# A change to a kernel

A Trainium2 kernel in raw Bass. Each change is traced through the code before it is run; then its result is given, and at the end why.

## The inputs

From the reference program:

~~~python
D_MODEL = 1024
BATCH = 1
SEQ = 512
DEPTH = 1
D_MIX = D_MODEL
D_A = D_MIX // 2
D_B = D_MIX - D_A
HEAD_A = 64
G_A = D_A // HEAD_A
HEAD_B = 64
H_B = D_B // HEAD_B
CHUNK = 128
DECAY_RANK = 64
ICLR_RANK = 64
LN_EPS = 1e-5
GN_EPS = 64e-5
ALPHA = (2 * DEPTH) ** 0.25
BETA = (8 * DEPTH) ** -0.25
N_COLS_A = 3 * D_A
N_COLS_B = 4 * D_B + DECAY_RANK + ICLR_RANK
N_COLS = N_COLS_A + N_COLS_B
DEPTH_2 = 2
N_MIXERS = 2
N_MLA = (DEPTH_2 + 1) // 2
N_HGRN = DEPTH_2 // 2
MLA_HEADS = 8
MLA_Q_LORA = 512
MLA_KV_LORA = 256
MLA_NOPE = 128
MLA_ROPE = 64
MLA_V = 128
ROPE_BASE = 10000.0
ATTN_BLOCK = 128
HGRN_HEADS = 8
HGRN_DK = D_MODEL // HGRN_HEADS
HGRN_DV = D_MODEL // HGRN_HEADS
HGRN_CHUNK = 32
D_FF = 4 * D_MODEL
EPS = 1e-6
_drawn_inputs = setup_inputs
def setup_inputs(seed=0):
    out = dict(first_inputs(seed))
    for name, value in second_inputs(seed + 1).items():
        if name != "x":
            out[name + "_2"] = value
    return out
def setup_inputs(seed=0):
    import zlib
    import numpy as np
    out = dict(_drawn_inputs(seed))
    spreads = {}
    factors = {'ln_v_g': 7.281,
     'ln_v_b': 28.845,
     'gn_g': 4.516,
     'gn_b': 3.895,
     'hgrn_lb_logits_2': 8.0,
     'b_spatial': 3.641}
    for name, (base, spread) in spreads.items():
        noise = np.random.default_rng([zlib.crc32(name.encode()), seed]).standard_normal(out[name].shape)
        drawn = base * np.exp(spread * noise) if base else spread * noise
        out[name] = __import__('jax').numpy.asarray(drawn.astype(out[name].dtype))
    for name, factor in factors.items():
        out[name] = (out[name] * factor).astype(out[name].dtype)
    return out
~~~

## The kernel

This version passes the check below. Parts that the changes do not touch are left out, as marked.

~~~python
from contextlib import ExitStack
import numpy as np
import concourse.bass as bass
from concourse import mybir
F32 = mybir.dt.float32
F32R = mybir.dt.float32r
I32 = mybir.dt.int32
ALU = mybir.AluOpType
ACT = mybir.ActivationFunctionType
AX = mybir.AxisListType.X
P = 128
def block_kernel(nc, x, c, w_ada, b_ada, w_in, mu_b, ln_v_g, ln_v_b, w_spatial, b_spatial, w0, w_up, a0, a_up,
# ... lines 13 to 15 left out
    T, D = x.shape[1], x.shape[2]
    KT = D // P
    TT = T // P
# ... lines 19 to 27 left out
    NOPE, ROPE = 128, 64
    QL = mla_q_norm.shape[1] // P
    KVL = mla_kv_norm.shape[1] // P
# ... lines 31 to 36 left out
    with ctx:
# ... lines 38 to 40 left out
        def at(name, kb, shape, dt=F32):
            placed[name] = nc.alloc_sbuf_tensor_at(name, shape, dt, offset=base + int(kb * 1024))
            return placed[name]
# ... lines 44 to 48 left out
        XH = at("resid", 24, [P, KT, T])
        AH = at("act_high", 40, [P, KT, T], F32R)
        AL = at("act_low", 56, [P, KT, T], F32R)
        M = at("mix_out", 72, [P, KT, T])
        HH = at("hid_high", 88, [P, KT, T], F32R)
        HL = at("hid_low", 104, [P, KT, T], F32R)
        TMP = [at(f"tmp{n}", 120 + 2 * n, [P, T]) for n in range(6)]
        R1 = at("rstd_a", 132, [P, T])
        R2 = at("rstd_b", 134, [P, T])
        SQA = at("sum_sq", 136, [P, T])
        ONES = at("ones", 138, [P, P])
        IDENT = at("ident", 138.5, [P, P])
        BONES = at("head_ones", 139, [P, P])
        COL = at("cols", 139.5, [P, 192])
        MOD = at("mod", 140.25, [P, 24])
        SMALL = at("small", 140.375, [P, 96])
        CST = at("consts", 140.75, [P, 8])
# ... lines 66 to 73 left out
        U = at("u_act", 141, [P, JA, T])
# ... lines 75 to 84 left out
        CS = at("decay_sum", 149, [P, JA, T])
# ... lines 86 to 102 left out
        S = at("state", 113.25, [P, JA, CH])
# ... lines 104 to 128 left out
        R3 = at("rstd_kv", 187, [P, T])
        SQK = at("sum_sq_kv", 189, [P, T])
# ... lines 131 to 138 left out
        SIN = at("sin", 197, [ROPE, T])
        ANG = at("angle", 199, [ROPE, T])
# ... lines 141 to 171 left out
        LBS = at("hg_bounds", 204.5, [P, 3 * HEADS])
        LBH = at("hg_bound", 204.75, [P, 2])
        LNSQ = at("ln_squares", 88, [P, KT, T])
        BON = at("bonus", 120, [P, JA, T])
        SQP = at("sq_prep", 120, [P, JA, T])
# ... lines 177 to 183 stand in the diff
        PRES = at("pre_scales", 140.59375, [P, TT])
        PB = [ctx.enter_context(nc.psum_tensor(f"bank{n}", [P, 512], F32)) for n in range(8)]
        rows, col_of = [], {}
        for name, src, n in (("gains", norm_gains.rearrange("l a (k p) -> (l a k) p", p=P), 8 * KT),
                             ("b_ada", b_ada.rearrange("(k p) -> k p", p=P), 3 * KT),
# ... lines 189 to 200 left out
                             ("kv_norm", mla_kv_norm.rearrange("l (k p) -> (l k) p", p=P), KVL),
# ... lines 202 to 207 left out
            rows.append((name, src, n))
# ... lines 209 to 215 left out
        O0 = B0 + 4 * JA + 1
# ... lines 217 to 256 left out
        free = {n: sem("free_" + n) for n in ("a", "b", "o", "mi", "h", "mo", "f0", "g", "go", "f1")}
# ... lines 258 to 277 left out
        ln_sq, ln_sub = sem("ln_sq"), sem("ln_sub")
        ln_pe, ln_dve, ln_act = sem("ln_pe"), sem("ln_dve"), sem("ln_act")
        nm_dve, nm_pe, nm_act, nm_sq = sem("nm_dve"), sem("nm_pe"), sem("nm_act"), sem("nm_sq")
        rp_ang, rp_sin = sem("rp_ang"), sem("rp_sin")
# ... lines 282 to 287 left out
        mx_out, resid_ready = sem("mx_out"), sem("resid_ready")
        m_relu, m_hid, m_hidlo = sem("m_relu"), sem("m_hid"), sem("m_hidlo")
        nm_dev, pre_sq, gained = sem("nm_dev"), sem("pre_sq"), sem("gained")
# ... lines 291 to 296 left out
        hf_sum, hf_stat, hf_dev, hf_diag, hf_rep = (sem("hf_" + n) for n in ("sum", "stat", "dev", "diag", "rep"))
# ... lines 298 to 300 left out
        def mla_pipeline(engine, step):
# ... lines 302 to 305 left out
            step(HEADS - 1, 1, HEADS - 2, 0, last=True)
            step(None, None, HEADS - 1, 1)
        def add_tile_squares(engine, use, src=M):
            for k in range(1, KT):
                engine.wait_ge(pre_sq, use * KT + k + 1)
                engine.tensor_tensor(SQA[:, :], (src[:, 0, :] if k == 1 else SQA[:, :]), src[:, k, :], ALU.add)
# ... lines 312 to 319 stand in the diff
        RQ, RQS, RQN = (SMALL[:, 32 + TT * n:32 + TT * (n + 1)] for n in range(3))
        DECAY_BANK, RATE_BANK, SPREAD_BANK, BONUS_BANK = (6, 7, 2, 3), (4, 5, 6, 7), (3, 4, 5, 6), (7, 2, 3, 4)
        LOWR, KEYS, RECV, VALS, GATE = 4 * JA, JA, 0, 2 * JA, 3 * JA
        MIXES = [LOWR] + [first + j for first in (KEYS, RECV, VALS, GATE) for j in range(JA)]
        def following(k):
# ... lines 325 to 345 left out
        def _(sp):
# ... lines 347 to 354 left out
            def load(c0, src, r=0, kt=8, m=P):
                if c0 >= 2:
                    sp.wait_ge(w_lo, c0 - 1 + r)
                sp.dma_start(WR[:, c0 % 2, 0:kt, 0:m], src).then_inc(w_loaded[c0 % 2], 16)
# ... lines 359 to 402 left out
        def _(gp):
# ... lines 404 to 427 left out
            for name, src, n in rows:
                if name:
                    t, r = divmod(at_row, P)
                    gp.dma_start(ROWS[r:r + n, t, :], src).then_inc(par_loaded, 16)
# ... lines 432 to 580 left out
        def _(pe):
            def job(c0, r, fr, n, kt=8, m=P, hi=AH, lo=AL, k0=0, token_major=False, ready=None, bank=None):
                s = c0 % 2
                bank = bank or PB[s]
# ... lines 585 to 827 left out
            def half_job(c, c0, bank, h, hi, lo, passes, hooks=None, k0=0, k1=KT, first=None, last=None):
                wh, wl = weights(c, c0)
                for k in range(k0, k1):
                    if first is not None:
                        pe.wait_ge(first[0], first[1] + k + 1)
# ... lines 833 to 873 left out
            def head(b, c0, fr, f0, n_act):
# ... lines 875 to 883 left out
                for i in range(2):
                    half_job(c1 + i, c0, head_bank(c1, i), 0, AH, AL, lo_pass, first=ready(act_lo, 0), last=AL,
# ... lines 886 to 888 left out
                half_job(c1 + 2, c0, head_bank(c1, 2), 0, AH, AL, all_passes, last=AL)
                for k in range(KT):
                    for i in range(3):
                        half_job(c1 + i, c0, head_bank(c1, i), 1, AH, AL, hi_passes, k0=k, k1=k + 1,
                                 first=ready(act_hi, 1) if i == 0 else None)
                for i in range(3):
                    half_job(c1 + i, c0, head_bank(c1, i), 1, AH, AL, lo_pass, last=AL,
                             first=ready(act_lo, 1) if i == 0 else None).then_inc(job_done, 1)
# ... lines 897 to 908 left out
            two_jobs(O0, free["o"], "out")
            for k in range(2, PILOT + 1):
                job(O0 + k, 0, free["o"], k + 1)
            pe.wait_ge(ln_dve, 1)
# ... lines 913 to 936 stand in the diff
                pe.wait_ge(nm_dve, norms[0])
                pe.matmul(PB[bank][:, :], ONES[:, :], src[:, :], start=True, stop=True).then_inc(nm_pe, 1)
            def column_sum():
                norms[0] += 1
                pe.wait_ge(nm_dve, norms[0])
                for t in range(TT):
                    mm = pe.matmul(PB[2][:, t:t + 1], SQA[:, t * P:(t + 1) * P], ONES[:, 0:1], start=True, stop=True)
                mm.then_inc(nm_pe, 1)
            two_jobs(I0, free["mi"], "mla")
            norm_sum()
            for j in range(2, QL + KVL):
                job(I0 + j, 0, free["mi"], 2 if j < 4 else j - 1, bank=LAT_BANK[j])
                if j == 2:
                    norm_sum(SQK, 3)
            job(H0 - 1, 0, free["mi"], QL + KVL + 1, m=ROPE)
            column_sum()
            pe.wait_ge(const_pool, 2)
            def step(n, sn, o, so, last=False):
# ... lines 955 to 961 left out
                def turn(q):
                    pe.wait_ge(h_pn, o * TT + q + 1)
                    for b in range(q + 1):
                        mm = pe.transpose(PB[4 + q % 2][:, b * P:(b + 1) * P], PRB[q][:, b * P:(b + 1) * P],
                                          IDENT[:, :])
# ... lines 967 to 1001 left out
                if o is None:
                    pe.wait_ge(cq_lo, QL + KVL)
# ... lines 1004 to 1066 left out
            def hgrn(n, o, second=False):
# ... lines 1068 to 1123 left out
                if o is not None:
                    pe.wait_ge(g_sq, o + 1)
                    pe.matmul(PB[7][:, :], ONES[:, :], OSQ[:, :], start=True, stop=True).then_inc(g_ss, 1)
# ... lines 1127 to 1150 left out
            def turn_out(h, k0, k1):
                for k in range(k0, k1):
                    pe.wait_ge(resid_ready, (2 * 3 + h + 1) * KT + k + 1)
# ... lines 1154 to 1169 left out
        def _(act):
# ... lines 1171 to 1174 left out
            def high(c0, r=0, kt=8, m=P):
                act.wait_ge(w_loaded[c0 % 2], (c0 // 2 + 1) * 16 + r * 8)
                if c0 >= 2:
                    act.wait_ge(job_done, c0 - 1 + r)
                act.activation(WH[:, c0 % 2, 0:kt, 0:m], WR[:, c0 % 2, 0:kt, 0:m], ACT.Copy).then_inc(w_hi, 1)
            for k in range(KT):
                act.wait_ge(x_turned, k + 1)
                act.activation(XH[:, k, :], PB[k % 6][:, :], ACT.Copy).then_inc(x_read, 1)
# ... lines 1183 to 1187 left out
            for k in range(KT):
                act.activation(AH[:, k, :], XH[:, k, :], ACT.Identity, scale=MOD[:, KT + k:KT + k + 1],
                               bias=MOD[:, k:k + 1]).then_inc(act_hi, 1)
# ... lines 1191 to 1216 left out
            def shifted(n):
# ... lines 1218 to 1220 left out
                act.activation(PR[:, n % 2, 1:T + 1], PB[(B0 + n) % 2][:, :], ACT.Copy).then_inc(p_copied, 1)
                act.drain()
                act.sem_inc(free["b"], 1)
            for n in range(4 * JA + 1):
# ... lines 1225 to 1237 left out
                elif n == 8:
# ... lines 1239 to 1243 left out
                    act.activation(HST[:, :], PB[2][0:NH, :], ACT.Sqrt, bias=CST[0:NH, 1:2]).then_inc(hs_sd, 1)
# ... lines 1245 to 1254 left out
            def step(k1, s1, k2, s2, k3, s3):
                if k1 is not None:
# ... lines 1257 to 1267 left out
                    act.activation(X1T[:, :, :].rearrange(flat), PB[2][:, 0:JA * CH], ACT.Copy).then_inc(pw_act, 1)
# ... lines 1269 to 1275 left out
                if k1 is not None:
                    act.wait_ge(mv_done, k1 + 1)
                    act.activation(ZS[s1][:, :, :].rearrange(flat), PB[0][:, 0:JA * CH], ACT.Copy).then_inc(mv_read, 1)
                if k1 is not None:
                    act.wait_ge(pw_pe, k1 * 4 + 2)
                    act.activation(X1T[:, :, :].rearrange(flat), PB[2][:, 0:JA * CH], ACT.Copy).then_inc(pw_act, 1)
                if k2 is not None:
                    act.wait_ge(in_pe, k2 * 4 + 3)
                    act.activation(F2[:, :, :].rearrange(flat), PB[5][:, 0:JA * CH], ACT.Copy).then_inc(in_act, 1)
                if k3 is not None:
                    act.wait_ge(s_new, k3 + 2)
                    act.activation(YT[:, :, bass.ds(k3 * CH, CH)],
                                   PB[7][:, 0:JA * CH].rearrange("p (j t) -> p j t", j=JA), ACT.Copy)\
                        .then_inc(y_read, 1)
                if k1 is not None:
                    act.wait_ge(pw_pe, k1 * 4 + 3)
                    act.activation(X1T[:, :, :].rearrange(flat), PB[2][:, 0:JA * CH], ACT.Copy).then_inc(pw_act, 1)
# ... lines 1293 to 1297 left out
            act.activation(HST[:, :], PB[6][0:NH, :], ACT.Sqrt, scale=1.0 / HB, bias=CST[0:NH, 2:3])\
                .then_inc(hs_sd, 1)
            high(O0 + 1)
            act.wait_ge(hs_rs, 2)
            for k in range(KT):
                if k >= JA:
                    act.wait_ge(ob_ready, k - JA + 1)
                src = U[:, k, :] if k < JA else CS[:, k - JA, :]
                act.activation(AH[:, k, :], src, ACT.Copy).then_inc(act_hi, 1)
            act.wait_ge(act_lo, 8 * (USE["out"] + 1))
# ... lines 1308 to 1331 stand in the diff
                    squares[0] += 1
                    if ready is not None:
# ... lines 1334 to 1344 stand in the diff
                    act.activation(AH[:, k, :], M[:, k, :], ACT.Identity, scale=GLN[:, k:k + 1],
                                   bias=BLN[:, k:k + 1]).then_inc(act_hi, 1)
                    act.activation(LNSQ[:, k, :], M[:, k, :], ACT.Identity, scale=GLN[:, k:k + 1],
                                   bias=BLN[:, k:k + 1]).then_inc(gained, 1)
                for k in range(KT):
                    act.wait_ge(act_lo, KT * USE["mla"] + k + 1)
                    act.activation(LNSQ[:, k, :], M[:, k, :], ACT.Square, scale=col("ln_g", k), bias=col("ln_b", k))\
# ... lines 1352 to 1360 stand in the diff
            def square_latent(j):
                squares_of(CQ[:, LAT[j]:LAT[j] + 1, :], 1, free["mi"], 3 + j)
            square_latent(0)
            high(I0 + 3)
# ... lines 1365 to 1371 stand in the diff
                act.wait_ge(cq_hi, k + 1)
                latent_high(QL + k)
            latent_high(0)
            latent_high(1)
            high(I0 + 6)
            act.wait_ge(rp_ang, 2)
            act.activation(COS[:, :], ANG[:, :], ACT.Sin).then_inc(rp_sin, 1)
            square_latent(4)
            latent_high(2)
            high(H0, kt=QL)
            square_latent(5)
            latent_high(3)
            high(H0 + 1, kt=QL, m=ROPE)
            norms[0] += 1
            act.wait_ge(nm_pe, norms[0])
            act.activation(RQ, PB[2][:, 0:TT], ACT.Sqrt, scale=1.0 / (QL * P), bias=CST[:, 3:4]).then_inc(nm_dev, 1)
            act.sem_inc(h_q, 1)
            def step(n, sn, o, so, last=False):
                def exponentials(q):
                    w = (q + 1) * P
                    act.wait_ge(h_mx, o * TT + q + 1)
                    act.activation(PRB[q][:, 0:w], PB[SBANK[q]][:, 0:w], ACT.Exp, scale=RQS[:, q:q + 1],
                                   bias=SMALL[:, 8 + q:9 + q], accum_out=SMALL[:, 16 + q:17 + q])
                    act.drain()
                    act.sem_inc(h_exp, 1)
                def turned(q):
                    act.wait_ge(h_pt, o * TT + q + 1)
                    act.activation(PT[:, q % 2, 0:q + 1, :].rearrange("p b s -> p (b s)"),
                                   PB[4 + q % 2][:, 0:(q + 1) * P], ACT.Copy).then_inc(h_ptr, 1)
                if n is None:
                    high(V0 + 1)
# ... lines 1403 to 1408 left out
                if n is not None:
                    act.wait_ge(job_done, n * 4 + H0 + 1)
                    act.activation(QN[sn][:, :], PB[H0 % 2][:, :], ACT.Copy).then_inc(h_q, 1)
# ... lines 1412 to 1420 left out
                if n is not None:
                    act.wait_ge(job_done, n * 4 + H0 + 3)
                    act.activation(KN[sn][:, :], PB[H0 % 2][:, :], ACT.Copy).then_inc(h_q, 1)
# ... lines 1424 to 1435 left out
            def high_x(c, c0, done=None):
# ... lines 1437 to 1439 left out
                act.activation(weights(c, c0)[0][:, :, :], WR[:, c % 2, :, :], ACT.Copy).then_inc(w_hi, 1)
            outs = [0]
            def square_out(k, cols, bank=None):
# ... lines 1443 to 1445 left out
                act.wait_ge(nm_sq, squares[0] + (0 if bank is None else 1))
                dst = TMP[(squares[0] - 1) % 2] if bank is None else bank
                act.activation(dst[:, cols], M[:, k, cols], ACT.Square).then_inc(nm_act, 1)
            def boundary(b, c0, gains, scaled=False, prefetched=True):
                whole = slice(0, T)
                last = gains is None
                def dev(h):
# ... lines 1453 to 1456 left out
                    else:
                        for t in range(h * HALF_T, (h + 1) * HALF_T):
                            act.activation(DEVC[:, t:t + 1], PB[2][:, t:t + 1], ACT.Sqrt, scale=PRES[:, t:t + 1],
                                           bias=CST[:, 3:4])
                    act.drain()
                    act.sem_inc(hf_dev, 1)
                def spread(h, k0, k1):
                    if last:
                        return
                    for k in range(k0, k1):
                        act.wait_ge(resid_ready, (2 * b + h + 1) * KT + k + 1)
# ... lines 1468 to 1503 left out
                for k in range(KT):
                    act.wait_ge(act_lo, (USE[b] + 1) * KT + k + 1)
                    act.activation(M[:, k, :], XH[:, k, :], ACT.Square).then_inc(pre_sq, 1)
            boundary(0, V0, (0, 2))
            def mlp(l, j0):
                act.sem_inc(f_up[l], 2)
                def up(q, first=False):
                    if first:
# ... lines 1512 to 1517 left out
                        high(j0 + 6)
                        hidden(0, 2, 1)
                    with act.Fori(KT // 2 - 1 if first else 0, KT // 2) as i:
                        for s in range(2):
                            high(j0 + 1 + s, q * 2 * KT + i * 2)
                            hidden(q, i, s)
                def hidden(q, i, s, bank=None):
                    act.wait_ge(job_done, j0 + 1 + s + q * 2 * KT + i * 2)
                    act.wait_ge(m_hid, l * NQ * KT + q * KT + i * 2 + s + 1)
                    act.activation(TMP[2 + s][:, :], (bank if bank is not None else PB[(j0 + s) % 2])[:, :], ACT.Relu)
# ... lines 1528 to 1530 left out
                    act.activation(HH[:, bass.ds(i * 2 + s, 1), :],
                                   TMP[2 + s][:, :].rearrange("p (a t) -> p a t", a=1), ACT.Square)\
                        .then_inc(m_relu, 1)
                def down(q):
                    with act.Fori(0, KT // 2) as i:
                        for s in range(2):
                            high(j0 + KT + 1 + s, q * 2 * KT + i * 2)
                up(0, first=True)
                down(0)
                norms[0] += 1
                if l == 0:
                    act.wait_ge(lb_diff, 1)
                    act.activation(LBS[:, HEADS:3 * HEADS], LBS[:, HEADS:3 * HEADS], ACT.Exp).then_inc(lb_exp, 1)
                with act.Fori(1, NQ - 1) as q:
                    up(q)
                    down(q)
                up(NQ - 1)
# ... lines 1548 to 1554 stand in the diff
                else:
                    act.wait_ge(g_sc, o + 1)
                    act.activation(KDT[:, :, :].rearrange("p t d -> p (t d)"), PB[3][:, :], ACT.Copy)\
                        .then_inc(g_kt, 1)
                if n is not None:
                    act.wait_ge(free["g"], n * 4 + 3)
                    act.activation(FG[:, :], TG[2][:, :], ACT.Sigmoid).then_inc(g_sig, 1)
                    if o is not None:
                        high(G0 + 2, n * 4)
                    act.wait_ge(g_f, n + 1)
                    act.activation(TG[2][:, :], FG[:, :], ACT.Ln).then_inc(g_ln, 1)
                    if o is not None:
                        high(G0 + 3, n * 4)
                    act.wait_ge(free["g"], n * 4 + 4)
                    act.activation(QG[:, :], TG[1][:, :], ACT.Silu).then_inc(g_sig, 1)
                if o is not None:
# ... lines 1571 to 1573 left out
                    act.activation(OG[:, :], PB[6][:, :], ACT.Copy)
                    act.activation(OSQ[:, :], PB[6][:, :], ACT.Square)
                    act.drain()
                    act.sem_inc(g_sq, 1)
                if n is not None:
                    act.wait_ge(g_diff, n + 1)
                    act.activation(QREL[:, :], LREL[:, :], ACT.Exp)
                    act.activation(KREL[:, :], LREL[:, :], ACT.Exp, scale=-1.0)
                    act.activation(KDEC[:, :], TG[0][:, :], ACT.Exp)
                    act.activation(QDEC[:, :], BG[:, :], ACT.Exp)
                    act.activation(EBL[:, :], BG[:, :].rearrange("p (c t) -> p c t", t=HC)[:, :, HC - 1], ACT.Exp)
# ... lines 1585 to 1588 left out
                if o is not None:
# ... lines 1590 to 1592 left out
                    act.activation(OSD[:, :], OSD[:, :], ACT.Exp, scale=-0.5).then_inc(g_sd, 1)
# ... lines 1594 to 1619 left out
        def _(dve):
            def bc(ap, n):
                return ap.unsqueeze(2).broadcast_to([ap.shape[0], ap.shape[1], n])
            def bc1(ap, n):
                return ap.unsqueeze(1).broadcast_to([ap.shape[0], n, ap.shape[1]])
            def tt(out_, a, b, op):
                return dve.tensor_tensor(out_, a, b, op)
            def stt(out_, a, sc, b, op0, op1):
                return dve.scalar_tensor_tensor(out=out_, in0=a, scalar=sc, in1=b, op0=op0, op1=op1)
            def after(signal, n=1):
                dve.drain()
                dve.sem_inc(signal, n)
            MUL, ADD, SUB = ALU.mult, ALU.add, ALU.subtract
# ... lines 1633 to 1659 left out
            for k in range(KT):
# ... lines 1661 to 1664 left out
                tt(AL[:, k, :], t[:, :], AH[:, k, :].bitcast(F32), SUB).then_inc(act_lo, 1)
# ... lines 1666 to 1696 left out
            dve.tensor_reduce(SMALL[:, 32:64], VSQ[:, :, :], AX, ADD).then_inc(v_ms, 1)
# ... lines 1698 to 1713 left out
            tt(vt, vt, bc1(LVB[:, :], TT), ADD).then_inc(v_ready, 1)
# ... lines 1715 to 1718 left out
            for j in range(JA):
                dve.wait_ge(sp_done, j + 1)
                t = TMP[4 + j % 2]
                tt(t[:, :].rearrange("p (c t) -> p c t", c=TT), PB[2 + j][:, :].rearrange("p (c t) -> p c t", c=TT),
                   bc1(BSP[:, j, :], TT), ADD).then_inc(oa_ready, 1)
# ... lines 1724 to 1737 left out
            tt(SIG[:, :, :], CS[:, :, :], SIG[:, :, :], SUB).then_inc(decay_ready, 1)
# ... lines 1739 to 1779 left out
            def copied(dst, bank, signal):
                dve.tensor_copy(dst[:, :, :].rearrange(flat), PB[bank][:, 0:JA * CH]).then_inc(signal, 1)
# ... lines 1782 to 1853 left out
            dve.wait_ge(job_done, O0)
# ... lines 1855 to 1864 left out
            after(gn_dve)
            dve.wait_ge(hs_sd, 2)
            dve.reciprocal(HST[:, :], HST[:, :])
            after(hs_rs)
            def low_out(k):
                src = U[:, k, :] if k < JA else CS[:, k - JA, :]
                dve.wait_ge(act_hi, 8 * USE["out"] + k + 1)
                tt(AL[:, k, :], src, AH[:, k, :].bitcast(F32), SUB).then_inc(act_lo, 1)
# ... lines 1873 to 1875 left out
            for j in range(JA):
# ... lines 1877 to 1887 left out
                tt(CS[:, j, :], KKN[:, j, :], G_[:, j, :], MUL)
                after(ob_ready)
            low_out(2 * JA - 1)
            def out_tile(k):
                dve.wait_ge(job_done, O0 + k + 1)
# ... lines 1893 to 1900 stand in the diff
                dve.drain()
            tt(GLN, col("ln_g", 0, KT), gain(0, 0, 0, KT), MUL)
# ... lines 1903 to 1913 stand in the diff
            dve.tensor_scalar(ANG[:, :], ANG[:, :], FC[:, 0:1], None, MUL)
            dve.drain()
            dve.tensor_scalar(ANGK[:, :], ANG[:, :], float(1 / (2 * np.pi)), None, MUL)
            dve.drain()
            dve.tensor_copy(SIN[:, :], ANGK[:, :])
# ... lines 1919 to 1921 left out
            hi2 = float(np.frombuffer((np.frombuffer(np.float32(hi2).tobytes(), np.uint32) & np.uint32(0xFFFFF000))
                                      .tobytes(), np.float32)[0])
            for part in (hi1, hi2, float(2 * np.pi - hi1 - hi2)):
                stt(ANG[:, :], SIN[:, :], -part, ANG[:, :], MUL, ADD)
# ... lines 1926 to 1979 stand in the diff
                inner = HALF_T * P
                def evict(k, cols, bank):
                    outs[0] += 1
                    if adding:
                        tt(M[:, k, cols], bank[:, cols], M[:, k, cols], ADD)
                    else:
                        dve.tensor_copy(M[:, k, cols], bank[:, cols])
# ... lines 1987 to 1989 left out
                def add_square(cols, first=False, bank=None):
                    squares[0] += 1
                    dve.wait_ge(nm_act, squares[0])
                    t = TMP[(squares[0] - 1) % 2] if bank is None else bank
                    if first:
                        dve.tensor_copy(SQA[:, cols], t[:, cols]).then_inc(nm_sq, 1)
                    else:
                        tt(SQA[:, cols], t[:, cols], SQA[:, cols], ADD).then_inc(nm_sq, 1)
                    dve.drain()
                def rstd(h):
# ... lines 2000 to 2003 left out
                    dve.reciprocal(RSTDC[:, ts], DEVC[:, ts])
# ... lines 2005 to 2012 left out
                def residual(h, k0, k1):
                    for k in range(k0, k1 + 1):
# ... lines 2015 to 2020 left out
                        if k > k0:
                            dve.sem_inc(resid_ready, 1)
                for k in range(WHOLE):
                    dve.wait_ge(job_done, c0 + k + 1)
                    evict(k, whole, PB[(c0 + k) % 2])
                    if k:
                        add_square(whole, first=(k == 1))
                for k in range(WHOLE, KT):
                    dve.wait_ge(half_done, SPLIT * b + k - WHOLE + 1)
                    evict(k, HALF[0], tail_bank(c0, k, 0))
                    if k == WHOLE:
                        add_square(whole)
                    if k < KT - 1:
                        add_square(HALF[0], bank=PB[5])
# ... lines 2035 to 2041 left out
                add_square(HALF[1], bank=PB[5])
                dve.wait_ge(job_done, c0 + KT - 1)
                evict(KT - 2, HALF[1], tail_bank(c0, KT - 2, 1))
                add_square(HALF[1], bank=PB[5])
# ... lines 2046 to 2050 left out
            def rope(dst, src, a, b):
                hf = ROPE // 2
                tt(a[0:ROPE, :], src, COS[:, :], MUL)
                tt(b[0:hf, :], src[hf:ROPE, :], SIN[hf:ROPE, :], MUL)
                tt(b[hf:ROPE, :], src[0:hf, :], SIN[0:hf, :], MUL)
                dve.drain()
# ... lines 2057 to 2063 stand in the diff
                t, total = TMP[(squares[0] - 1) % 2], (SQK if j < KVL else SQA)
                if j in (0, KVL):
                    dve.tensor_copy(total[:, :], t[:, :]).then_inc(nm_sq, 1)
                else:
                    tt(total[:, :], total[:, :], t[:, :], ADD).then_inc(nm_sq, 1)
                dve.drain()
                if j in (KVL - 1, QL + KVL - 1):
                    dve.sem_inc(nm_dve, 1)
            def latent(j):
                dve.wait_ge(job_done, I0 + j + 1)
                tt(CQ[:, LAT[j], :], LAT_BANK[j][:, :], R1[:, :], MUL)
                dve.drain()
                dve.sem_inc(free["mi"], 1)
            def latent_low(j):
                k = LAT[j]
                dve.wait_ge(cqh_ready, j + 1)
                stt(CQL[:, k, :], CQ[:, k, :], col("q_norm", k) if k < QL else col("kv_norm", k - QL),
                    CQH[:, k, :].bitcast(F32), MUL, SUB).then_inc(cq_lo, 1)
# ... lines 2082 to 2088 left out
            dve.wait_ge(rp_sin, 1)
            dve.tensor_scalar(ANG[:, :], ANG[:, :], float(np.pi / 2), None, ADD)
            dve.drain()
            dve.tensor_scalar(COS[:, :], ANG[:, :], float(np.pi), float(-2 * np.pi), ALU.is_gt, MUL)
            dve.drain()
            tt(ANG[:, :], ANG[:, :], COS[:, :], ADD)
            dve.drain()
            dve.tensor_scalar(ANG[:, :], ANG[:, :], -3.1415925, 3.1415925, ALU.max, ALU.min)
# ... lines 2097 to 2103 stand in the diff
            latent_square(3)
            for j in range(4):
                latent_low(j)
            for k in range(3, 5):
                residual(k)
# ... lines 2109 to 2114 left out
            dve.tensor_scalar(SIN[ROPE // 2:ROPE, :], SIN[ROPE // 2:ROPE, :], -1.0, None, MUL)
            latent_square(5)
            latent_low(5)
            dve.wait_ge(rp_sin, 2)
            dve.wait_ge(job_done, H0)
            tt(TMP[2][0:ROPE, :], PB[(H0 - 1) % 2][0:ROPE, :], R1[0:ROPE, :], MUL)
            dve.drain()
            rope(KR[:, :], TMP[2][0:ROPE, :], TMP[4], TMP[5])
            after(kr_ready)
            devs[0] += 1
            dve.wait_ge(nm_dev, devs[0])
            dve.reciprocal(RQ, RQ)
# ... lines 2127 to 2131 left out
            def step(n, sn, o, so, last=False):
                def row_max(q):
# ... lines 2134 to 2140 left out
                    tt(SMALL[:, 8 + q:9 + q], SMALL[:, q:q + 1], RQN[:, q:q + 1], MUL).then_inc(h_mx, 1)
# ... lines 2142 to 2193 left out
            def mlp(l, j0):
# ... lines 2195 to 2197 left out
                def up(q):
                    with dve.Fori(0, KT // 2) as i:
                        for s in range(2):
# ... lines 2201 to 2205 left out
                            tt(HL[:, bass.ds(i * 2 + s, 1), :], TMP[4 + s][:, :].rearrange("p (a t) -> p a t", a=1),
                               HH[:, bass.ds(i * 2 + s, 1), :].bitcast(F32), SUB).then_inc(m_hidlo, 1)
                def down(q, first):
                    with dve.Fori(0, KT // 2) as i:
                        for s in range(2):
                            dve.wait_ge(job_done, q * 2 * KT + i * 2 + j0 + KT + s + 1)
                            m = M[:, bass.ds(i * 2 + s, 1), :]
                            ps = PB[(j0 + s) % 2][:, :].rearrange("p (a t) -> p a t", a=1)
                            if first:
# ... lines 2215 to 2222 left out
                dve.tensor_scalar(PREC[:, :], PB[2][:, TT:2 * TT], 1.0 / D, 1e-6, MUL, ADD)
                dve.drain()
                dve.reciprocal(PREC[:, :], PREC[:, :])
                dve.drain()
                stt(PRES[:, :], PREC[:, :], 1.0 / D, PREC[:, :], MUL, MUL)
# ... lines 2228 to 2231 left out
                    up(q)
                    down(q, False)
                up(NQ - 1)
                if l == 0:
                    dve.sem_inc(free["g"], 2)
# ... lines 2237 to 2243 stand in the diff
                    dve.wait_ge(job_done, n * 4 + G0 + j + 1)
                    bank = head_bank(G0, j) if o is None else PB[4] if second and j == 0 else PB[(G0 + j) % 2]
                    tt(dst[:, :], bank[:, :], R1[:, :], MUL).then_inc(free["g"], 1)
                if o is not None:
                    dve.wait_ge(const_pool, 3)
# ... lines 2249 to 2251 left out
                if n is not None:
# ... lines 2253 to 2262 left out
                    after(g_f)
                    dve.tensor_scalar(KG[:, :], FG[:, :], -1.0, 1.0, MUL, ADD)
                if o is not None:
# ... lines 2266 to 2268 left out
                    for k in range(T // HC - 1):
# ... lines 2270 to 2272 left out
                        else:
                            stt(ST[:, k + 1, :], ST[:, k, :], EBL[:, k:k + 1], ps, MUL, ADD).then_inc(g_st, 1)
# ... lines 2275 to 2302 left out
            def low_of_output(o):
                dve.wait_ge(act_hi, o + 8 * USE["hgrn_o"] + 1)
                tt(HL[:, bass.ds(o, 1), :], OG[:, :].rearrange("p (a t) -> p a t", a=1),
                   HH[:, bass.ds(o, 1), :].bitcast(F32), SUB).then_inc(act_lo, 1)
# ... lines 2307 to 2338 left out
~~~

## The check

Each version is built for the chip and then run in the instruction-level simulator with its race detector on. The run must end, and the outputs must be finite and agree with the reference within bounds. A version can fail by a data race, a semaphore race, a deadlock, NaN or inf, wrong values, a read of memory that it has not written, or a refusal by the build. The simulator fills memory that was never written with NaN and refuses most reads of bytes that still belong to an earlier tile.

## Change 1, to the kernel above

~~~diff
--- before.py
+++ after.py
@@ -177,7 +177,6 @@
         FC = at("inv_freq_sb", 205, [ROPE, 1])
         OTOK = at("out_tok", 88, [P, TT, D])
         DIAG = at("rstd_diag", 134, [P, TT, P])
-        DIAGM = at("mean_diag", 132, [P, TT, P])
         DEVC = at("dev_cols", 140.5, [P, TT])
         RSTDC = at("rstd_cols", 140.53125, [P, TT])
         PREC = at("pre_cols", 140.5625, [P, TT])
@@ -312,8 +311,7 @@
                 engine.drain()
             engine.sem_inc(nm_dve, 1)
         SBANK = (2, 3, 7, 2)
-        PILOT = KT // 2
-        LNM, LNV, LNR, LNMR = (SMALL[:, 44 + TT * n:44 + TT * (n + 1)] for n in range(4))
+        PILOT = 2
         GLN, BLN = MOD[:, 0:KT], MOD[:, KT:2 * KT]
         LAT_BANK = (PB[1], PB[0], PB[4], PB[5], PB[1], PB[0])
         LAT = [QL + k for k in range(KVL)] + list(range(QL))
@@ -913,24 +911,13 @@
             pe.matmul(PB[2][:, :], ONES[:, :], SQA[:, :], start=True, stop=True).then_inc(ln_pe, 1)
             for k in range(PILOT + 1, KT):
                 job(O0 + k, 0, free["o"], k + 1)
-            def columns(c, src, first=False, last=False):
-                for t in range(TT):
-                    mm = pe.matmul(PB[5][:, c + t:c + t + 1], src[:, t * P:(t + 1) * P], ONES[:, 0:1],
-                                   start=first and t == 0, stop=last and t == TT - 1)
-                return mm
             pe.wait_ge(ln_dve, 2)
-            columns(0, SQA, first=True)
-            columns(TT, SQK)
-            for k in (KT - 2, KT - 1):
-                pe.wait_ge(ln_sub, k + 1)
-                columns(0, M[:, k, :])
-                pe.wait_ge(ln_sq, k + 1)
-                mm = columns(TT, LNSQ[:, k, :], last=k == KT - 1)
-            mm.then_inc(ln_pe, 1)
-            for n, diag in ((3, DIAG), (4, DIAGM)):
-                pe.wait_ge(ln_dve, n + 1)
-                pe.matmul(PB[n][:, :], ONES[:, :], diag[:, :, :].rearrange("p t s -> p (t s)"), start=True, stop=True)\
-                    .then_inc(ln_pe, 1)
+            pe.matmul(PB[3][:, :], ONES[:, :], SQA[:, :], start=True, stop=False)
+            pe.matmul(PB[4][:, :], ONES[:, :], SQK[:, :], start=True, stop=False)
+            pe.wait_ge(free["o"], KT + 2)
+            pe.matmul(PB[3][:, :], ONES[:, :], M[:, KT - 1, :], start=False, stop=True).then_inc(ln_pe, 1)
+            pe.wait_ge(ln_sq, KT)
+            pe.matmul(PB[4][:, :], ONES[:, :], LNSQ[:, KT - 1, :], start=False, stop=True).then_inc(ln_pe, 1)
             norms = [0]
             def norm_sum(src=SQA, bank=2):
                 norms[0] += 1
@@ -1308,24 +1295,33 @@
             act.dma_start(PIX[:, :], positions[0].partition_broadcast(ROPE)).then_inc(pos_loaded, 16)
             act.dma_start(FC[:, :], inv_freq).then_inc(pos_loaded, 16)
             def square_centred(k):
-                act.wait_ge(ln_sub, k + 1)
+                if k <= PILOT:
+                    act.wait_ge(ln_sub, k + 1)
+                else:
+                    act.wait_ge(free["o"], k + 3)
                 act.activation(LNSQ[:, k, :], M[:, k, :], ACT.Square).then_inc(ln_sq, 1)
-            for k in range(2, KT - 1):
+            for k in range(2, 6):
                 high(O0 + k)
-            act.wait_ge(ln_pe, 1)
-            act.activation(R2[:, :], PB[2][:, :], ACT.Copy, scale=1.0 / (PILOT * P)).then_inc(ln_act, 1)
             for k in range(3):
                 square_centred(k)
-            high(O0 + KT - 1)
-            for k in range(3, 6):
-                square_centred(k)
+            high(O0 + 6)
+            square_centred(3)
+            high(O0 + 7)
+            act.wait_ge(rp_ang, 1)
+            act.activation(SIN[:, :], ANG[:, :], ACT.Sin).then_inc(rp_sin, 1)
+            square_centred(4)
+            act.activation(SMALL[:, 44:44 + TT], CST[:, 3:4].broadcast_to([P, TT]), ACT.Ln)
+            square_centred(5)
             high(I0)
-            square_centred(KT - 2)
+            square_centred(6)
             high(I0 + 1)
-            act.activation(LNV, CST[:, 3:4].broadcast_to([P, TT]), ACT.Sqrt)
             square_centred(KT - 1)
+            act.wait_ge(ln_pe, 2)
+            act.activation(R1[:, :], PB[3][:, :], ACT.Square, scale=1.0 / D).then_inc(ln_act, 1)
             act.wait_ge(ln_dve, 3)
-            act.activation(LNV, LNV, ACT.Sqrt, bias=CST[:, 0:1]).then_inc(ln_act, 1)
+            act.activation(R2[:, :], R2[:, :], ACT.Ln, bias=CST[:, 0:1])
+            act.drain()
+            act.activation(PB[5][:, :], R2[:, :], ACT.Exp, scale=-0.5).then_inc(ln_act, 1)
             norms, squares = [0], [0]
             def squares_of(src, n, ready, first):
                 for k in range(n):
@@ -1334,11 +1330,12 @@
                         act.wait_ge(ready, first + k)
                     act.wait_ge(nm_sq, squares[0])
                     act.activation(TMP[(squares[0] - 1) % 2][:, :], src[:, k, :], ACT.Square).then_inc(nm_act, 1)
-            def deviation(n, eps=3, dst=R2, bank=2):
+            def rstd_of(n, dst, bank, eps=3):
                 norms[0] += 1
                 act.wait_ge(nm_pe, norms[0])
-                act.activation(dst[:, :], PB[bank][:, :], ACT.Sqrt, scale=1.0 / n, bias=CST[:, eps:eps + 1])\
-                    .then_inc(nm_dev, 1)
+                act.activation(dst[:, :], PB[bank][:, :], ACT.Ln, scale=1.0 / n, bias=CST[:, eps:eps + 1])
+                act.drain()
+                act.activation(dst[:, :], dst[:, :], ACT.Exp, scale=-0.5).then_inc(nm_dev, 1)
             def pre_norm_of_mla():
                 for k in range(KT):
                     act.wait_ge(resid_ready, k + 1)
@@ -1352,9 +1349,7 @@
                         .then_inc(pre_sq, 1)
             pre_norm_of_mla()
             high(I0 + 2)
-            deviation(D)
-            act.wait_ge(rp_ang, 1)
-            act.activation(SIN[:, :], ANG[:, :], ACT.Sin).then_inc(rp_sin, 1)
+            rstd_of(D, R1, 2)
             def latent_high(k):
                 g = col("q_norm", k) if k < QL else col("kv_norm", k - QL)
                 act.activation(CQH[:, k, :], CQ[:, k, :], ACT.Copy, scale=g).then_inc(cqh_ready, 1)
@@ -1365,7 +1360,7 @@
             square_latent(1)
             high(I0 + 4)
             square_latent(2)
-            deviation(KVL * P, dst=R3, bank=3)
+            rstd_of(KVL * P, R3, 3)
             high(I0 + 5)
             square_latent(3)
             for k in range(KVL):
@@ -1548,7 +1543,7 @@
                 boundary(1 + 2 * l, j0 + 2 * KT * NQ - KT, (1, 0) if l == 0 else None, scaled=True, prefetched=False)
             mlp(0, F0)
             high(G0 + 4)
-            deviation(D)
+            rstd_of(D, R1, 2)
             def hgrn(n, o, second=False):
                 if o is None:
                     high(G0 + 5)
@@ -1893,8 +1888,10 @@
                 stt(M[:, k, :], PB[(O0 + k) % 2][:, :], MOD[:, 2 * KT + k:2 * KT + k + 1], XH[:, k, :], MUL, ADD)\
                     .then_inc(free["o"], 1)
                 dve.drain()
-            def centre(k):
-                tt(M[:, k, :], M[:, k, :], R2[:, :], SUB).then_inc(ln_sub, 1)
+            def centred(tile):
+                return stt(tile, PB[2][:, :], -1.0 / (PILOT * P), tile, MUL, ADD)
+            def add_centred(k):
+                tt(SQA[:, :], M[:, 0, :] if k == 1 else SQA[:, :], M[:, k, :], ADD)
             def add_square(k):
                 dve.wait_ge(ln_sq, k + 1)
                 tt(SQK[:, :], LNSQ[:, 0, :] if k == 1 else SQK[:, :], LNSQ[:, k, :], ADD)
@@ -1903,11 +1900,18 @@
             tt(BLN, col("ln_b", 0, KT), gain(0, 0, 0, KT), MUL)
             for k in range(PILOT):
                 out_tile(k)
-                if k == 0:
-                    dve.tensor_copy(SQA[:, :], M[:, k, :])
-                else:
-                    tt(SQA[:, :], SQA[:, :], M[:, k, :], ADD)
+            tt(SQA[:, :], M[:, 0, :], M[:, 1, :], ADD)
             after(ln_dve)
+            out_tile(2)
+            dve.wait_ge(ln_pe, 1)
+            for k in (3, 4):
+                centred(XH[:, k, :])
+            dve.drain()
+            out_tile(3)
+            for k in range(3):
+                centred(M[:, k, :]).then_inc(ln_sub, 1)
+            for k in range(5, KT):
+                centred(XH[:, k, :])
             dve.wait_ge(pos_loaded, 32)
             dve.tensor_copy(ANG[:, :], PIX[:, :])
             dve.drain()
@@ -1926,54 +1930,46 @@
                 dve.drain()
             dve.tensor_scalar(ANG[:, :], ANG[:, :], -3.1415925, 3.1415925, ALU.max, ALU.min)
             after(rp_ang)
-            out_tile(PILOT)
+            out_tile(4)
+            for k in (1, 2):
+                add_centred(k)
+                add_square(k)
+            out_tile(5)
+            for k in (3, 4):
+                add_centred(k)
+                add_square(k)
+            add_centred(5)
+            out_tile(6)
+            add_centred(6)
+            add_square(5)
+            add_square(6)
+            dve.sem_inc(ln_dve, 1)
+            out_tile(7)
+            dve.sem_inc(free["mi"], 2)
+            dve.wait_ge(ln_pe, 2)
+            def less_mean(k):
+                stt(M[:, k, :], PB[3][:, :], -1.0 / D, M[:, k, :], MUL, ADD)
+            less_mean(0)
+            less_mean(1)
+            dve.wait_ge(ln_pe, 3)
             dve.wait_ge(ln_act, 1)
-            for k in range(3):
-                centre(k)
-            out_tile(PILOT + 1)
-            for k in range(3, PILOT + 2):
-                centre(k)
-            dve.drain()
-            tt(SQA[:, :], M[:, PILOT, :], M[:, PILOT + 1, :], ADD)
-            add_square(1)
-            add_square(2)
-            out_tile(PILOT + 2)
-            centre(PILOT + 2)
-            for k in range(3, PILOT + 2):
-                add_square(k)
-            dve.sem_inc(ln_dve, 1)
-            out_tile(PILOT + 3)
-            centre(PILOT + 3)
-            dve.wait_ge(ln_pe, 2)
-            dve.tensor_scalar(LNM, PB[5][:, 0:TT], 1.0 / D, None, MUL)
-            dve.drain()
-            stt(LNR, LNM, -1.0, LNM, MUL, MUL)
-            dve.drain()
-            stt(LNV, PB[5][:, TT:2 * TT], 1.0 / D, LNR, MUL, ADD)
+            stt(R2[:, :], PB[4][:, :], 1.0 / D, R1[:, :], MUL, SUB)
             after(ln_dve)
+            less_mean(2)
+            less_mean(3)
+            dve.drain()
             dve.wait_ge(ln_act, 2)
-            dve.reciprocal(LNR, LNV)
-            dve.drain()
-            tt(LNMR, LNM, LNR, MUL)
-            tt(DIAG[:, :, :], bc1(IDENT[:, :], TT), bc(LNR, P), MUL).then_inc(ln_dve, 1)
-            dve.drain()
-            tt(DIAGM[:, :, :], bc1(IDENT[:, :], TT), bc(LNMR, P), MUL).then_inc(ln_dve, 1)
-            dve.sem_inc(free["mi"], 2)
-            dve.wait_ge(ln_pe, 4)
-            for k in range(KT + 1):
-                if k < KT:
-                    tt(M[:, k, :], M[:, k, :], PB[3][:, :], MUL)
-                if k:
-                    tt(M[:, k - 1, :], M[:, k - 1, :], PB[4][:, :], SUB).then_inc(resid_ready, 1)
+            for k in range(KT):
+                tt(M[:, k, :], M[:, k, :], PB[5][:, :], MUL).then_inc(resid_ready, 1)
+                if k + 4 < KT:
+                    less_mean(k + 4)
                 dve.drain()
             def residual(k):
                 dve.tensor_scalar(XH[:, k, :], M[:, k, :], col("ln_g", k), col("ln_b", k), MUL, ADD)
             squares, devs = [0], [0]
-            def inverse(dst, src=R2):
+            def rstd_ready():
                 devs[0] += 1
                 dve.wait_ge(nm_dev, devs[0])
-                dve.reciprocal(dst[:, :], src[:, :])
-                dve.drain()
             outs = [0]
             def boundary(b, c0, fr, layer, which, adding=False):
                 whole = slice(0, T)
@@ -2057,7 +2053,7 @@
                 return tt(dst, a[0:ROPE, :], b[0:ROPE, :], ADD)
             dve.sem_inc(nm_sq, 2)
             add_tile_squares(dve, 0, LNSQ)
-            inverse(R1)
+            rstd_ready()
             def latent_square(j):
                 squares[0] += 1
                 dve.wait_ge(nm_act, squares[0])
@@ -2097,7 +2093,7 @@
             after(rp_ang)
             latent_square(2)
             latent(3)
-            inverse(R3, R3)
+            rstd_ready()
             for k in range(QL, QL + KVL):
                 tt(CQ[:, k, :], CQ[:, k, :], R3[:, :], MUL)
                 after(cq_hi)
@@ -2237,7 +2233,7 @@
                 boundary(1 + 2 * l, j0 + 2 * KT * NQ - KT, f_dn[l], l, 3, adding=True)
             mlp(0, F0)
             add_tile_squares(dve, 2)
-            inverse(R1)
+            rstd_ready()
             dve.wait_ge(const_pool, 3)
             def hgrn(n, o, second=False):
                 def scaled(j, dst):
~~~

### Trace

1. Hunks in diff order.
- `DIAGM` (132 KiB) goes; `R1` keeps those bytes.
- `PILOT` becomes 2; `LNM`, `LNV`, `LNR` and `LNMR` go.
- PE: column sums and diagonal matmuls go. Full sums go into PB[3] (`SQA`, then `M[7]`) and PB[4] (`SQK`, then `LNSQ[7]`), with `ln_pe` reaching 3.
- ACT: squares wait on `ln_sub` or `free["o"]`. The first `Sin` moves earlier. A warm-up `Ln` writes `SMALL[:, 44:48]`. `R1` takes a square of PB[3], and PB[5] takes an `Exp`.
- ACT: `deviation` becomes `rstd_of` (Ln, drain, Exp), with its calls for `R1` and `R3`.
- DVE: `centred` on `XH` and `M`, `add_centred`, `less_mean`; `free["mi"]` is raised earlier. `inverse` becomes `rstd_ready`.

2. PE output jobs with PILOT = 2. `for k in range(2, PILOT + 1)` runs k = 2 alone with threshold 3; k = 3 to 7 need 4 to 8. The old thresholds and the new `free["o"], KT + 2` fit a starting credit of 2 plus one per tile. The line giving the credit is left out. Job 2 then needs tile 0, job 3 tile 1, and job 7 tile 5. `ln_dve` 1 needs only tiles 0 and 1, so the PB[2] matmul runs and job 3 follows.

3. Is the pilot mean applied exactly once to every tile? DVE runs `out_tile(2)`, waits for `ln_pe` 1, and centres `XH[3]` and `XH[4]`. It drains before `out_tile(3)` builds `M[3]` from the centred `XH`. `M[0..2]` are centred directly, and `XH[5..7]` before tiles 5 to 7, with the drains of the angle code between. Scale -1/256 matches two tiles of 128 features. PB[2] is next written by `norm_sum`, behind `nm_dve`, which follows these reads in DVE's work. Closed.

4. Can a square read an unfinished tile? k = 0..2 wait for `ln_sub` 1..3, incremented by `centred` itself. k = 3 waits for `free["o"]` 6 (2 + 4 tiles), k = 6 for 9, k = 7 for 10. The increment sits on the `stt` that writes M, so it signals completion. Closed.

5. Is there a cycle between ACT and DVE?
- `high(O0 + 5)` needs `job_done` O0+4, hence job 3 and tile 1.
- Squares 0..2 need `out_tile(3)`, hence job 3, whose `high` came earlier.
- DVE finishes the angle and raises `rp_ang` before `out_tile(4)`. Job 4 needs tile 2.
- ACT's `high(O0 + 6)` needs job 4; `high(O0 + 7)` needs job 5, hence tile 3. Neither needs the add that DVE is waiting on.
- `add_square(4)` needs `ln_sq` 5; square 4 needs tile 4, already made.
- `add_square(6)` needs `ln_sq` 7. Before it ACT runs `high(I0)`, which needs job 6 and hence tile 4.
- `high(I0 + 1)` needs job 7, hence tile 5.

The `ln_dve` increments are 1, then 2 after `add_square(6)`, then 3 after R2. ACT's wait for 3 comes after it has raised `ln_act` to 1, which DVE needs. No cycle.

6. Is SQA complete and drained? `add_centred(1)` starts from `M[:, 0, :]`, after `ln_pe` 1 has released SQA from the PE. Each of 1 to 4 is followed by `add_square`, whose drain is printed after the diff region. 5 is followed by `out_tile(6)` and its drain, and 6 by two drained squares. SQA holds tiles 0..6, SQK squares 0..6, and the PE adds tile 7 to each. The two groups use different banks, each opened with `start=True`, so the `has_written` clearing of one leaves the other alone.

7. Arithmetic: R1 = (PB[3]/D)², R2 = PB[4]/D - R1, then Ln with `CST[:, 0:1]`, the epsilon the removed Sqrt used, and Exp at -0.5. This is the reciprocal deviation of values shifted by the pilot; `less_mean` subtracts the remaining mean. Each stt or tt has one PSUM tensor input. The ACT write to PB[5] is fp32, which the Trainium skill allows.

8. M is updated in place. `less_mean(0)` and `less_mean(1)` follow `ln_sq` 7 in DVE's program. The PE's read of `M[7]` and its square are complete at `ln_pe` 3, before `less_mean(7)` at loop trip k = 3. Trip 0 multiplies `M[0]` and prepares `M[4]`; trip 3 prepares `M[7]`; trip 7 prepares nothing. A drain ends each trip, and `M[0..3]` are drained earlier. The eight `resid_ready` increments are attached to the multiplies.

9. `act.activation(R1[:, :], PB[3][:, :], ACT.Square, ...)` waits only for `ln_pe` 2; so does DVE's `less_mean(0)`, which reads PB[3]. Are the two ordered? `ln_act` 1 is waited for only after `less_mean(1)`, so no. The Trainium skill's PSUM page says two engines reading one bank and quadrant together collide on silicon. That is a real chip hazard on four shared quadrants, and the reads probably overlap: roughly 0.6 µs each from one release. Neither access writes, so there is no read-write race and both values are fixed by the PE. Whether the race detector counts read-with-read is not settled by any printed line. This remains open.

10. `free["mi"]` is now raised before the statistics. Could a latent job overwrite PB[4] or PB[5] too soon? The PE reaches job I0+2 only after `norm_sum`'s wait on `nm_dve`, which follows `add_tile_squares(dve, 0, LNSQ)` in DVE order, after the last PB[5] multiply. PB[4] was read before that. PB[0] and PB[1] were drained by `out_tile(7)` before the increment. Closed.

11. `rstd_of` writes R1 or R3 in two steps with a drain between, and only the second raises `nm_dev`. Its `nm_pe` wait sits behind DVE's sums, after the earlier R1 readers shown. The `nm_dev` order stays R1, R3, RQ, R1 with matching `devs` steps. The early `Sin` needs `rp_ang` 1, and DVE changes ANG again only after `rp_sin` 1. `SMALL[:, 44:48]` lies above RQN, which ends at 44.

12. Weighing: semaphore counts, drains, values and bank reuse all close. The riskiest new access is the PB[3] double read of step 9. It is unsafe on silicon by the skill's account and would be B if reads are counted. As both accesses only read and the values are ordered by `ln_pe`, a finite matching result is slightly more likely. The forecast is a narrow pass.

Verdict before the run: it passes the check (chance of passing: 56 in 100).

### Result

The version failed with a data race.

~~~text
PsumBankConflict: PSUM bank conflict (core 0): Activation READ(bank3) and the earlier DVE READ(bank3) both use PSUM bank 3, partitions 0-31, and nothing orders them: the earlier instruction is DVE instruction #480 and engine Activation is only synchronized with DVE instructions through #478.
Prior Instruction I-11187 : DVE TensorScalarPtr out=[dt.float32@mix_out_55_set+512:[[4096, 128], [1, 512]]] in=[dt.float32@bank3_set:[[512, 128], [1, 512]], -0.0009765625, dt.float32@mix_out_55_set+512:[[4096, 128], [1, 512]]] op0=AluOpType.mult reverse0=False op1=AluOpType.add reverse1=False apply_transpose=False is_tensor_scalar_addr=False is_scalar_tensor_tensor=True is_tensor_tensor_scan=False negate_second_output=False 
Current Instruction I-8678 : ACT Activation wait:S[ln_pe]>=2 out=[dt.float32@rstd_a_64_set:[[512, 128], [1, 512]]] in=[dt.float32@bank3_set:[[512, 128], [1, 512]], 0, 0.0009765625, 0] func=ActivationFunctionType.Square  update:S[ln_act]++1
~~~

## Trying a fix

Step 9 found it: the bank3 pair is DVE #480, whose input offset of 512 makes it `less_mean(1)`, and ACT's `ACT.Square` into `R1`. The detector counts two reads. `dve.wait_ge(ln_act, 1)` must precede `less_mean(0)`, covering both calls and adding no semaphore.

~~~diff
--- before.py
+++ after.py
@@ -1950,8 +1950,8 @@
             def less_mean(k):
                 stt(M[:, k, :], PB[3][:, :], -1.0 / D, M[:, k, :], MUL, ADD)
+            dve.wait_ge(ln_act, 1)
             less_mean(0)
             less_mean(1)
             dve.wait_ge(ln_pe, 3)
-            dve.wait_ge(ln_act, 1)
             stt(R2[:, :], PB[4][:, :], 1.0 / D, R1[:, :], MUL, SUB)
             after(ln_dve)
~~~

ACT raises `ln_act` to 1 when its square of PB[3] completes, so every `less_mean` read now follows it. ACT reaches that square needing nothing beyond `out_tile(7)`, so the earlier wait adds no cycle, and no count changes. ACT's later `Exp` into PB[5] shares no bank with `less_mean(2)` or `less_mean(3)`. The remaining risk is a fault hidden after this point, in the `rstd_of` calls or their values, so a pass is likely but not assured. Chance of passing: 85 in 100.

The patched version passed the check.

The run confirms that moving the wait ends the conflict, and no second fault shows; the patched version was not run on a chip. The patch cures the fault: all of `less_mean`'s reads of PB[3] now follow ACT's square. Placing both calls below the old position of `dve.wait_ge(ln_act, 1)` would order them equally.

## Why change 1 failed

The rule comes from the PSUM page of the Trainium skill and is applied by the message: two engines may not access one bank and quadrant at the same time, reads against reads included. Before the change, DVE alone read PB[3] in this normalization, so no second reader needed an order.

The chip has the fault too: the skill page measures ScalarE-read with VectorE-read raising `PSUM_COLLISION` on 20 of 20 executes with overlapping streams, with colliding readers mostly getting wrong data. No run of this kernel on a chip is shown.

The trace in hindsight. Step 9 reached the two engines' reads and the missing order, then let them go. It said "Neither access writes, so there is no read-write race and both values are fixed by the PE." That took the absence of a write as enough, although the same step had just called the pair a real chip hazard. The same skill page it cited says that reads against reads are included and that colliding readers mostly return wrong data, so the values are not fixed by the PE alone.

Step 9 also left open whether the detector counts two reads; the failing run shows that it does. Step 12 then ranked the unordered pair below a pass because the data seemed right. It should have ranked first, since no wait orders the pair on any schedule. The patched version passed with that order supplied and nothing else changed.

The recounted job, tile and square thresholds in steps 2, 4 and 5 agree with the printed lines, given the starting credit of 2 in `free["o"]`, whose line is left out.

To carry over. When a change gives a second engine an access, even a read, to a PSUM bank and quadrant that another engine accesses, find a wait that orders the two accesses; one producer's semaphore releasing both orders neither, and the PSUM page counts two engines' simultaneous reads of one bank and quadrant as a collision.
